# A change to a kernel

A Trainium2 kernel in raw Bass. Each change is traced through the code before it is run; then its result is given, and at the end why.

## The inputs

From the reference program:

~~~python
D_MODEL = 1024
BATCH = 1
SEQ = 256
DEPTH = 2
CHUNK = 64
MEM_LEN = 256
Q_BLOCK = 128
RMS_EPS = 1e-6
NEG_INF = -1e30
FOX_HEAD_DIM = 64
FOX_HEADS = (D_MODEL // 2) // FOX_HEAD_DIM
DIFF_QK_DIM = 64
DIFF_V_DIM = 2 * DIFF_QK_DIM
DIFF_HEADS = (D_MODEL // 2) // DIFF_V_DIM
ATTN_IN_WIDTH = 3 * FOX_HEADS * FOX_HEAD_DIM + FOX_HEADS + DIFF_HEADS * (4 * DIFF_QK_DIM + DIFF_V_DIM)
MLSTM_HEADS = 4
MLSTM_V_DIM = D_MODEL // MLSTM_HEADS
MLSTM_QK_DIM = MLSTM_V_DIM // 2
MLSTM_CONV = 4
MLSTM_IN_WIDTH = 2 * MLSTM_HEADS * MLSTM_QK_DIM + 2 * MLSTM_HEADS * MLSTM_V_DIM + 2 * MLSTM_HEADS
XATTN_HEADS = 4
XATTN_HEAD_DIM = D_MODEL // XATTN_HEADS
D_FF = 256 * math.ceil(8 * D_MODEL / 3 / 256)
FFN_CONV = 3
N_EVEN = (DEPTH + 1) // 2
N_ODD = DEPTH // 2
GRID_W = 64
CTX_LEN = 256
ROPE_BASE = 10000.0
EPS = 1e-6
MLA_HEADS = 8
MLA_NOPE = 64
MLA_ROPE = 32
MLA_QK = MLA_NOPE + MLA_ROPE
MLA_V = 64
MLA_Q_RANK = 384
MLA_KV_RANK = 256
GQA_HEADS = 8
GQA_KV_HEADS = 2
def setup_inputs(seed=0):
    out = dict(first_inputs(seed))
    for name, value in second_inputs(seed + 1).items():
        if name != "x":
            out[name + "_2"] = value
    return out
def setup_inputs(seed=0):
    import zlib
    import numpy as np
    out = dict(_drawn_inputs(seed))
    spreads = {}
    factors = {'mix_norm': 2.738,
     'xattn_norm': 8.0,
     'mem_norm': 8.0,
     'ffn_norm': 3.289,
     'diff_lk1': 8.0,
     'diff_lq2': 8.0,
     'diff_subln': 5.982,
     'mlstm_b_i': 64.0,
     'mlstm_head_norm': 8.0,
     'ffn_conv_b': 3.367,
     'final_norm': 2.994,
     'ctx_2': 3.317,
     'b_mod_2': 4.074,
     'g_norm1_2': 8.0,
     'g_norm2_2': 6.572,
     'g_cq_2': 8.0,
     'g_ckv_2': 8.0,
     'g_qn_mla_2': 8.0,
     'g_kn_mla_2': 8.0,
     'g_qn_gqa_2': 8.0,
     'g_kn_gqa_2': 8.0,
     'conv_b_2': 8.0}
    for name, (base, spread) in spreads.items():
        noise = np.random.default_rng([zlib.crc32(name.encode()), seed]).standard_normal(out[name].shape)
        drawn = base * np.exp(spread * noise) if base else spread * noise
        out[name] = __import__('jax').numpy.asarray(drawn.astype(out[name].dtype))
    for name, factor in factors.items():
        out[name] = (out[name] * factor).astype(out[name].dtype)
    return out
~~~

## The kernel

This version passes the check below. Parts that the changes do not touch are left out, as marked.

~~~python
from contextlib import ExitStack
import numpy as np
import concourse.bass as bass
from concourse import mybir
F32 = mybir.dt.float32
ALU = mybir.AluOpType
ACT = mybir.ActivationFunctionType
AX_X = mybir.AxisListType.X
P = 128
D = 1024
DK = D // P
T = 256
# ... lines 13 to 18 left out
RING = 4
# ... lines 20 to 23 left out
def wide_tiles(name, k_tiles, col, row=0):
    return [(name, row + k * P, col + n * P, P, P) for k in range(k_tiles) for n in range(4)]
def cut(tiles, size=4 * DK):
# ... lines 27 to 74 left out
def ffn_stages(s, up, down):
    tiles = []
# ... lines 77 to 84 left out
        for tiles in slabs:
# ... lines 86 to 135 left out
SUBLN_SCALE = 1.0 / (1.0 - LAMBDA_INIT) ** 2
# ... lines 137 to 143 left out
    def tick(self, sem, *label):
        self.value[sem] = self.value.get(sem, 0) + 1
        assert label not in self.found, label
        self.found[label] = (sem, self.value[sem], 0)
        if self.open is not None:
            self.open.append(label)
        return self.handles[sem], 1
# ... lines 151 to 155 left out
    def of(self, *label, turn=0, back=0):
        if self.known is None:
            return self.handles["tensor_done"], 1
        sem, value, per_turn = self.known[label]
        return self.handles[sem], value + (turn - back) * per_turn if per_turn else value
# ... lines 161 to 166 left out
        self.before = dict(self.c.value)
# ... lines 168 to 180 left out
def two_blocks(nc, x_in, mem_in, ctx_in, c_in, small_in, weights_in, mod_in, out, known):
    table, _ = slab_table()
    cols, n_small = small_columns()
    first_slab = {}
    for g, (stage, _, _) in enumerate(table):
        first_slab.setdefault(stage, g)
    with ExitStack() as ctx:
        def sb(name, shape):
            return ctx.enter_context(nc.sbuf_tensor(name, shape, F32))
# ... lines 190 to 195 left out
        tick, of = C.tick, C.of
        TD, SD, VD, GD = "tensor_done", "scalar_done", "vector_done", "gpsimd_done"
        CD, MD = "conv_done", "mod_done"
        slots = [sb(f"slot{i}", [P, SLOT_TILES * P]) for i in range(2)]
        X = sb("X", [P, DK, 2 * T])
        XN = sb("XN", [P, DK, 2 * T])
        SQ = sb("SQ", [P, DK, 2 * T])
        small = sb("small", [P, n_small])
        arena = sb("arena", [P, ARENA])
        PR = sb("probs", [P, RING, 512])
        PTR = sb("probs_t", [P, 2, 512])
        RT = sb("rms", [P, 2, 512])
        pair_min = sb("pair_min", [P, RING, 4])
        pair_sum = sb("pair_sum", [P, RING, 4])
# ... lines 210 to 215 stand in the diff
        GAIN = sb("modulated_gain", [P, 2, 2, DK, 2])
        PS = ctx.enter_context(nc.psum_tensor("PS", [P, 8, 512], F32))
        def area(at, *shape):
            n = int(np.prod(shape))
            v = arena[:, at:at + n]
            names = " ".join("abc"[:len(shape)])
            return v.rearrange(f"p ({names}) -> p {names}", **{"abc"[i]: shape[i] for i in range(1, len(shape))}) \
                if len(shape) > 1 else v
# ... lines 224 to 231 left out
        OG = area(12288, DK, T)
        H = area(0, FM, 512)
# ... lines 234 to 239 left out
        QN = area(0, 4, 512)
        QR = area(2048, 2, 512)
        KN = area(3072, 4, 512)
        KR = area(5120, 2, 512)
        KRAW = area(6144, 512)
        spare = [area(6656, 3, 512), area(17920, 3, 512)]
        SQ_GQ = [PR[:, 0:2, :], spare[1][:, 0:2, :]]
# ... lines 247 to 251 left out
        QG = area(10240, 4, 512)
        KG = area(12288, 512)
        VG = area(12800, 4, P)
        FR = area(13312, 4, 512)
        OM = area(15360, 4, 512)
        OQ = area(17408, 4, 512)
        OF = SQ[:, 0:4, :]
        CQ = area(15360, 3, 512)
        CKV = area(16896, 2, 512)
        AB = spare[0][:, 0:2, :].rearrange("p r (l e) -> p r l e", l=2)
        Y = area(0, 8, 512)
        GT = PR
# ... lines 264 to 266 left out
        def col(name, i=0, lo=0, hi=P):
            a, n = cols[name]
            assert i < n
            return small[lo:hi, a + i:a + i + 1]
        def eps_col(kind, lo=0, hi=P):
            return col("eps", EPS_OF[kind], lo, hi)
        ident = sm("identity")
# ... lines 274 to 278 left out
        def claim(pe, bank):
            for label in lent.pop(bank, []):
                pe.wait_ge(*of(*label))
        def lend(bank, *labels):
            lent[bank] = list(labels)
# ... lines 284 to 308 left out
        def tensor_norm(pe, s, units, first=0, end=None):
            for u, un in list(enumerate(units))[first:end]:
# ... lines 311 to 317 left out
                for j in pieces:
                    chunks = chunks_of(j)
                    pe.wait_ge(*(of(s, "folded", u) if j == 0 and last > 1 else of(s, "sq", u, j)))
# ... lines 321 to 326 left out
        def scalar_square(act, s, units, u, j):
            src, sq, _ = units[u]["pieces"][j]
            for label in units[u]["ready"][j]:
                act.wait_ge(*of(*label))
            act.activation(sq, src, ACT.Square).then_inc(*tick(SD, s, "sq", u, j))
        def scalar_root(act, s, units, u):
# ... lines 333 to 336 left out
            act.activation(RT[0:un["parts"], u % 2, 0:un["n"]], un["pieces"][0][2][0], ACT.Sqrt)\
                .then_inc(*tick(SD, s, "rt", u))
        def scalar_shifts(act, s, units, u):
            for j, (o, _, _, shift, _) in enumerate(units[u]["outs"]):
                if shift is not None:
                    act.wait_ge(*of(s, "scaled", u, j))
                    act.activation(o, o, ACT.Identity, bias=shift).then_inc(*tick(SD, s, "out", u, j))
        def scalar_norm(act, s, units, after=()):
            for label in after:
                act.wait_ge(*of(*label))
            for u in range(len(units) + 1):
                if u < len(units):
                    if u >= units[u]["ring"]:
                        act.wait_ge(*of(s, "rstd", u - units[u]["ring"]))
# ... lines 351 to 373 left out
        def vector_norm(dve, s, units, outs=True):
# ... lines 375 to 390 left out
            dve.tensor_scalar(w, mean, un["scale"], EPS_VALUE[un["eps"]], ALU.mult, ALU.add)\
# ... lines 392 to 403 left out
        def norm_x(s, src, dst, gain, ready, segs, shift=None, scale=1.0, span=None):
# ... lines 405 to 414 left out
        def tensor_linear(pe, s, jobs, j0=0):
# ... lines 416 to 450 left out
        def reads_linear(eng, sem, which, s, jobs, j0=0):
# ... lines 452 to 461 left out
                    op(eng).then_inc(*tick(sem, s, "read", j, r))
# ... lines 463 to 547 left out
        def w_of(s, what, i, turn, back=0):
# ... lines 549 to 756 left out
        def gpsimd_up_seven(pool, s, n, early=None):
# ... lines 758 to 769 left out
            def body(i, turn, m):
# ... lines 771 to 778 left out
                dst = H[:, m - 1, 0:n] if turn is None else H[:, bass.ds(m - 1, 1), 0:n]
# ... lines 780 to 947 left out
        def tensor_attention(pe, s, units, ready=(), midway=None):
# ... lines 949 to 965 left out
            def turn(u):
                un = units[u]
                bank = TBANK + u % 2
                claim(pe, bank)
                pe.wait_ge(*of(s, "probs", u))
                for a, b in un["blocks"]:
                    mm = pe.transpose(PS[:, bank, b:b + P], PR[:, u % RING, a:a + P], ident)
                mm.then_inc(*tick(TD, s, "turned", u))
                lend(bank, (s, "probs_t", u))
# ... lines 975 to 995 left out
        def scalar_attention(act, s, units, midway=None):
            def exps(u):
# ... lines 998 to 1009 left out
                for i, (c0, c1, _) in enumerate(un["rows"]):
                    op = act.activation(pr[:, c0:c1], src[:, c0:c1], ACT.Exp, bias=st_min[:, u % RING, i:i + 1],
                                        scale=-1.0, accum_out=st_sum[:, u % RING, i:i + 1])
# ... lines 1013 to 1028 left out
        def vector_attention(dve, s, units):
            def minima(u):
# ... lines 1031 to 1036 left out
                if un["kind"] == "mlstm":
                    if u >= RING:
                        dve.wait_ge(*of(s, "turned", u - RING))
# ... lines 1040 to 1044 left out
                if un["rows"][0][2] is not None:
                    if u >= RING:
                        dve.wait_ge(*of(s, "turned", u - RING))
# ... lines 1048 to 1057 left out
            def recip(u):
# ... lines 1059 to 1078 left out
                if un["kind"] == "minus_lambda":
                    dve.wait_ge(*of(s, "rec", u))
                    dve.tensor_scalar(rec, rec, tiny[:, 8:9], None, ALU.mult).then_inc(*tick(VD, s, "rec2", u))
            def copy_t(u):
                un = units[u]
                dve.wait_ge(*of(s, "turned", u))
# ... lines 1085 to 1104 left out
        def tensor_pairs(pe, s, units, ready, early=None, late=None):
# ... lines 1106 to 1116 left out
            def turn(u):
                un = units[u]
                for i in (1, 0):
                    claim(pe, 4 + i)
                    pe.wait_ge(*of(s, "probs", u, i))
                    for a, b in un["blocks"]:
                        mm = pe.transpose(PS[:, 4 + i, b:b + P], PR[:, 2 * (u % 2) + i, a:a + P], ident)
                    mm.then_inc(*tick(TD, s, "turned", u, i))
                    lend(4 + i, (s, "probs_t", u, i))
# ... lines 1126 to 1149 left out
        def scalar_pairs(act, s, units, early=()):
            def exps(u):
                un = units[u]
                act.wait_ge(*of(s, "min", u))
                if u >= 2:
                    act.wait_ge(*of(s, "turned", u - 2, 0))
                if u >= RING:
                    act.wait_ge(*of(s, "rec", u - RING))
                src = PS if un["rows"][0][2] is None else PR
                for i in range(2):
# ... lines 1160 to 1166 stand in the diff
                un = units[u]
                if un["out_last"]:
                    act.wait_ge(*of(s, "values", u))
                    act.activation(un["dst"], PS[:, 6 + un["out"] % 2, 0:T], ACT.Copy)\
                        .then_inc(*tick(SD, s, "out", un["out"]))
            def copy_t(u):
                act.wait_ge(*of(s, "turned", u, 1))
# ... lines 1174 to 1176 left out
                act.activation(PT[u % 2][:, 1, 0:n], PS[:, 5, 0:n], ACT.Copy).then_inc(*tick(SD, s, "probs_t", u, 1))
# ... lines 1178 to 1186 left out
        def vector_pairs(dve, s, units):
            def minima(u):
# ... lines 1189 to 1192 left out
                if units[u]["rows"][0][2] is not None:
                    if u >= 2:
                        dve.wait_ge(*of(s, "turned", u - 2, 0))
                    for i in range(2):
                        for j, (c0, c1, mask) in enumerate(units[u]["rows"]):
                            op = dve.tensor_tensor_reduce(
                                PR[:, 2 * (u % 2) + i, c0:c1], PS[:, 2 * (u % 2) + i, c0:c1], mask, 1.0, BIG, ALU.add,
                                ALU.min, pair_min[:, u % RING, i * n + j:i * n + j + 1])
                    op.then_inc(*tick(VD, s, "min", u))
                    return
# ... lines 1203 to 1209 stand in the diff
                if u >= RING:
                    for i in range(2):
                        dve.wait_ge(*of(s, "probs", u - RING, i))
                dve.reciprocal(pair_rec[:, u % RING, 0:n], pair_sum[:, u % RING, 0:n]).then_inc(*tick(VD, s, "rec", u))
                dve.wait_ge(*of(s, "rec", u))
                if units[u].get("minus_lambda"):
                    second = pair_rec[:, u % RING, n // 2:n]
                    dve.tensor_scalar(second, second, tiny[:, 8:9], None, ALU.mult).then_inc(*tick(VD, s, "rec2", u))
# ... lines 1218 to 1224 left out
            def copy_t(u):
                dve.wait_ge(*of(s, "turned", u, 0))
# ... lines 1227 to 1246 left out
        def feature_jobs(rhs, ready, n_tiles, reads, k_tiles=DK, segs=(0,), bank0=0, width=P, j0=0):
# ... lines 1248 to 1250 left out
            for j in range(n_tiles // per):
                bank = (bank0 + j) % 4
                groups = [(PS[0:width, bank, i * n:(i + 1) * n], [(width, rhs(k), ready(k)) for k in range(k_tiles)])
# ... lines 1254 to 1256 left out
        def copy_op(dst, src):
            return lambda e: e.tensor_copy(dst, src)
        def act_op(dst, src, func=ACT.Copy, **kw):
            return lambda e: e.activation(dst, src, func, **kw)
        def copies(_, bank):
            return PS[:, bank, :].rearrange("p (i t) -> p i t", i=2)
        def tensor_tokens(pe, s, lhs, token_tiles, k_tiles, halves, bank0, cols_n=512, ready=None, between=None, ring=4):
# ... lines 1264 to 1286 left out
        def reads_tokens(act, s, dsts, bank0, cols_n=512, ring=4):
            for j, dst in enumerate(dsts):
# ... lines 1289 to 1292 left out
                act.activation(dst, src, ACT.Copy).then_inc(*tick(SD, s, "tokread", j))
# ... lines 1294 to 1297 left out
        def add_norm(s, units, after=()):
            add(tensor=lambda pe: tensor_norm(pe, s, units), scalar=lambda a: scalar_norm(a, s, units, after),
                vector=lambda d: vector_norm(d, s, units), gpsimd=lambda p: gpsimd_norm(p, s, units))
        def add_linear(s, jobs, j0=0):
# ... lines 1302 to 1304 left out
        def memory_keys(q):
            groups = [(PS[:, 5, i * T:(i + 1) * T],
# ... lines 1307 to 1325 left out
        def add_tokens(s, lhs, token_tiles, k_tiles, halves, bank0, dsts, cols_n=512, ready=None, ring=4):
            add(tensor=lambda pe: tensor_tokens(pe, s, lhs, token_tiles, k_tiles, halves, bank0, cols_n, ready, ring=ring),
                scalar=lambda a: reads_tokens(a, s, dsts, bank0, cols_n, ring))
        def add_attention(s, units, ready=(), midway=(None, None)):
# ... lines 1330 to 1333 left out
        def add_pairs(s, units, ready=(), early=(None, ()), late=None):
# ... lines 1335 to 1337 left out
        def add_ffn(s, block, segs, norm, gate=None, aside=None, halves=None):
            n = T * len(segs)
            early = block == "b"
# ... lines 1341 to 1365 left out
        def add_out(s, rhs, ready, k_tiles, segs, gate=None, needs=None, then=None, mod=None):
            def reads(j, bank):
# ... lines 1368 to 1404 left out
        def add_out_halves(s, rhs, ready, k_tiles, last, gate, norms, x_at, part=seg, seven=None):
# ... lines 1406 to 1408 left out
            bank_of = lambda m: {6: 3, 7: 1}[m] if seven else m % 4
# ... lines 1410 to 1494 left out
        def half_norms(s, gain, before, shift=None):
# ... lines 1496 to 1576 left out
        def lstm_units():
            units = []
            for h in range(4):
# ... lines 1580 to 1589 left out
                bias = [tiny[:, 16 + 4 * i + h:17 + 4 * i + h] for i in range(2)]
# ... lines 1591 to 1598 left out
        def vector_start(dve):
            dve.wait_ge(sems["loaded_rest"], 16)
            dve.memset(tiny[:, 63:64], 0.0).then_inc(sems[CD], PAIRS)
            C.value[CD] = PAIRS
            dve.memset(tiny[:, 62:63], 0.0).then_inc(sems[MD], 1)
            C.value[MD] = 1
# ... lines 1605 to 1614 stand in the diff
            dve.wait_ge(*of("lambda", "difference"))
            dve.tensor_scalar(tiny[:, 8:9], tiny[:, 4:5], -LAMBDA_INIT, None, ALU.add)\
                .then_inc(*tick(VD, "lambda", "ready"))
        def tensor_start(pe):
# ... lines 1619 to 1623 left out
        def scalar_start(act):
            act.wait_ge(sems["loaded_rest"], 16)
            act.wait_ge(*of("lambda", "sums"))
            act.activation(tiny[:, 2:4], PS[:, 5, 0:2], ACT.Exp).then_inc(*tick(SD, "lambda", "exps"))
# ... lines 1628 to 1630 left out
        for l in range(2):
            mixnorm = norm_x(f"mixnorm{l}", X, XN, lambda m, g, l=l: col(f"mix_norm{l}", m), prev_ready, [0])
            if l == 0:
# ... lines 1634 to 1642 left out
                def vector_mem_gain(dve):
                    dve.wait_ge(sems["loaded_mem"], 16)
                    for m in range(DK):
                        dve.tensor_scalar(MEMG[:, m, :], MEM[:, m, :], col("mem_norm0", m), None, ALU.mult)\
                            .then_inc(*tick(VD, "memnorm", "gain", m))
                def vector_mem_rstd(dve):
                    dve.wait_ge(*of("memnorm", "rstd", 0))
# ... lines 1650 to 1678 left out
            if l == 0:
                fw = sm("fox_w").rearrange("p (k h) -> p k h", k=DK)
                gates = dict(bank=4, groups=[(PS[0:8, 4, 0:T], [(fw[:, k, :], xn(k), ready(k)) for k in range(DK)])],
                             reads=[("vector", lambda e: e.tensor_scalar(rows[0:8, 3, :], PS[0:8, 4, 0:T],
# ... lines 1683 to 1703 left out
                un = [dict(pieces=[(O1[:, 4 + h, :], SQ[:, h, 0:T], [SQ[:, h, 0:T]])], parts=P, ones=ones, n=T,
                           scale=SUBLN_SCALE / P, eps="subln", ring=4, spare=OG[:, h, :], ready=[[("fox", "out", 4 + h)]],
# ... lines 1706 to 1715 left out
            else:
# ... lines 1717 to 1768 left out
                def lstm_reads(j, bank):
                    out_ = []
                    for i in range(2):
                        m = 2 * j + i
                        dst = SQ[:, m, 0:T]
                        out_.append(("scalar", act_op(dst, PS[:, bank, i * T:(i + 1) * T], ACT.Copy,
                                                      scale=tap(m, 3))))
# ... lines 1776 to 1795 left out
                def scalar_silu(act):
                    for m in range(0, 8, 2):
                        act.wait_ge(*of("lstmconv", 0, m + 1))
                        dst = (Q1 if m < 4 else K1)[:, m % 4:m % 4 + 2, :]
# ... lines 1800 to 1823 left out
                un = [dict(pieces=[(O1[:, 2 * h:2 * h + 2, :], SQ[:, 2 * h:2 * h + 2, 0:T],
                                    [SQ[:, 2 * h, 0:T], SQ[:, 2 * h + 1, 0:T]])], parts=P, ones=ones, n=T,
                           scale=1.0 / 256, eps="plain", ring=4, spare=Q1[:, 4 + h, :],
# ... lines 1827 to 1842 left out
                def gpsimd_headnorm(pool, un=un):
                    for h in range(4):
                        pool.wait_ge(*of("headnorm", "rstd", h))
# ... lines 1846 to 1889 left out
        for l in range(2):
# ... lines 1891 to 1911 left out
            order = (1, 0) if l == 0 else (0, 1)
            norm_of = ["bnorm0", "bnorm_ctx"] if l == 0 else ["bnorm1x", "bnorm1c"]
            def tensor_kv(pe, s=s, jobs=jobs, order=order, norm_of=norm_of, inside=l == 0):
                w = next_tiles(pe, 4 * DK)
                for g in order:
                    for j in range(4):
# ... lines 1918 to 1933 left out
                        if g == order[1]:
                            lend(j, *[(s, "read", j, r) for r in range(len(jobs[j]["reads"]))])
            add(tensor=tensor_kv, scalar=lambda a, s=s, jobs=jobs: reads_linear(a, SD, "scalar", s, jobs),
                vector=lambda d, s=s, jobs=jobs: reads_linear(d, VD, "vector", s, jobs))
            add_tokens(s, lambda k, t: XN[:, k, t * P:(t + 1) * P], 4, DK, 1, 0,
# ... lines 1939 to 1947 stand in the diff
            else:
                jobs = []
                for j in range(6):
                    tiles = [[0, 1], [2], [3, 4], [5, 6], [7, 8], [9, 10]][j]
                    bank = j % 4
                    groups = [(PS[:, bank, i * T:(i + 1) * T], [(P, xq(k), None) for k in range(DK)])
                              for i in range(len(tiles))]
                    t0, n = tiles[0], len(tiles)
# ... lines 1956 to 1970 stand in the diff
                pe.wait_ge(*of(*ready))
                pe.matmul(PS[:, bank, 0:T], rot, ap[:, 0:T], start=True, stop=True).then_inc(*tick(TD, ro, "rot", name))
                lend(bank, (ro, "sin", name))
            def gpsimd_cos(pool, name, ap, cs, ro=ro):
                pool.wait_ge(*of(ro, "rot", name))
                pool.tensor_tensor(ap[:, 0:T], ap[:, 0:T], cs, ALU.mult).then_inc(*tick(GD, ro, "cos", name))
            def vector_sin(dve, name, tmp, sn, bank, before=None, ro=ro):
                if before:
                    dve.wait_ge(*of(ro, "done", before))
                dve.wait_ge(*of(ro, "rot", name))
                dve.tensor_tensor(tmp, PS[:, bank, 0:T], sn, ALU.mult).then_inc(*tick(VD, ro, "sin", name))
            def gpsimd_done(pool, name, ap, tmp, ro=ro):
                pool.wait_ge(*of(ro, "sin", name))
# ... lines 1984 to 1988 left out
            add_norm_aside(f"kvnorm{l}", [dict(
                pieces=[(CKV, SQ[:, 0:2, :], [SQ[:, 0, :], SQ[:, 1, :]])], parts=P, ones=ones, n=512,
                scale=1.0 / 256, eps="plain", ring=2, ready=[[(f"kv{l}", "read", 1, 0)]],
# ... lines 1992 to 1994 left out
            add(gpsimd=lambda p, cos=gpsimd_cos, done=gpsimd_done, m=rope_m, t=kr_tmp: (cos(p, "KRAW", KRAW, m[1]),
                                                                                        done(p, "KRAW", KRAW, t)),
                vector=lambda d, sin=vector_sin, m=rope_m, t=kr_tmp: sin(d, "KRAW", t, m[2], 5))
            add_norm_aside(f"qnorm{l}", [dict(
                pieces=[(CQ[:, :, 0:nq], SQ[:, 2:5, 0:nq], [SQ[:, i, 0:nq] for i in (2, 3, 4)])], parts=P,
                ones=ones, n=nq, scale=1.0 / 384, eps="plain", ring=2, ready=[[q_read(0), q_read(1), q_read(2)]],
# ... lines 2001 to 2013 stand in the diff
                pe.wait_ge(*of(f"kvnorm{l}", "out", 0, 0))
                pe.wait_ge(*of(f"kvnorm{l}", "out", 0, 1))
                for m in range(4):
                    claim(pe, m)
# ... lines 2018 to 2024 left out
                for h in range(6):
                    claim(pe, h % 4)
                    for k in range(3):
                        mm = pe.matmul(PS[:, h % 4, 0:nq], next_tiles(pe), CQ[:, k, 0:nq], start=k == 0, stop=k == 2)
# ... lines 2029 to 2038 stand in the diff
                        act.activation(KN[:, m, :], PS[:, m, :], ACT.Copy).then_inc(*tick(SD, s, "kread", m))
                reads_tokens(act, s, [VA[:, t, :] for t in range(4)], 0)
                for m in range(4):
# ... lines 2042 to 2050 stand in the diff
                    op.then_inc(*tick(VD, hn, "unused_set"))
                for m in range(0, 4, 2):
                    dve.wait_ge(*of(s, "k", m))
# ... lines 2054 to 2060 stand in the diff
                return sm("pick_halves")[:, 6 - 2 * i:38 - 2 * i] if name == "halves" else \
                    sm("pick_quarters")[:, 4 - 4 * i:36 - 4 * i] if name == "quarters" else \
                    sm("pick_all")[:, 8 * i:8 * i + 32]
            stat_groups = [
                [(pick("all", 0), SQ_KR, 512, (f"kv{l}", "read", 2, 0))]
# ... lines 2066 to 2072 stand in the diff
                    stat_groups[g].insert(0, (pick("all", 1), SQ_KR, 512, (f"kv{l}", "read", 2, 0)))
            def tensor_stat(pe, hn=hn, stat_groups=stat_groups, nq=nq):
                claim(pe, STAT)
                if nq < 512:
                    pe.wait_ge(*of(hn, "unused_set"))
                for i in range(7):
                    for g, terms in enumerate(stat_groups):
                        if i < len(terms):
                            lhs, sq, n, label = terms[i]
# ... lines 2082 to 2084 left out
                mm.then_inc(*tick(TD, hn, "stat"))
                lend(STAT, (hn, "w"))
            def scalar_stat(act, hn=hn):
                act.wait_ge(*of(hn, "w"))
                act.activation(RST, WST, ACT.Sqrt).then_inc(*tick(SD, hn, "rt"))
            def vector_stat(dve, hn=hn):
                dve.wait_ge(*of(hn, "stat"))
                dve.tensor_scalar(WST, PS[:, STAT, :], sm("stat")[:, 0:1], sm("stat")[:, 1:2], ALU.mult, ALU.add)\
# ... lines 2093 to 2097 left out
                dve.tensor_tensor(WST, IST, RST, ALU.mult).then_inc(*tick(VD, hn, "t"))
                dve.wait_ge(*of(hn, "t"))
                dve.scalar_tensor_tensor(out=RST, in0=RST, scalar=-0.5, in1=WST, op0=ALU.mult, op1=ALU.mult)\
                    .then_inc(*tick(VD, hn, "rt*t"))
                dve.wait_ge(*of(hn, "rt*t"))
                dve.scalar_tensor_tensor(out=RST, in0=RST, scalar=1.5, in1=WST, op0=ALU.add, op1=ALU.mult)\
# ... lines 2104 to 2125 stand in the diff
                g, _, _, _, heads, _, _, _ = tiles[name, t]
                each = P // heads
                claim(pe, bank)
                pe.wait_ge(*of(hn, "rstd"))
                for i in range(heads):
                    mm = pe.matmul(PS[each * i:each * (i + 1), bank, 0:n], select(32 * g + heads * t + i, each), RST[:, 0:n],
                                   start=True, stop=True, skip_group_check=True)
                mm.then_inc(*tick(TD, hn, "spread", name, t))
                lend(bank, (hn, "out", name, t))
            def vector_out(dve, name, t, hn=hn, ro=ro, tiles=tiles, bank_of=bank_of):
                g, dst, src, n, _, _, gain, _ = tiles[name, t]
                if name == "KR" and t == 0:
                    dve.wait_ge(*of(ro, "done", "KRAW"))
                dve.wait_ge(*of(hn, "spread", name, t))
                dve.scalar_tensor_tensor(out=dst, in0=src, scalar=gain, in1=PS[:, bank_of["S", name, t], 0:n],
                                         op0=ALU.mult, op1=ALU.mult).then_inc(*tick(VD, hn, "out", name, t))
# ... lines 2142 to 2144 left out
            fu = [(g, g4) for g in segs for g4 in range(4)]
# ... lines 2146 to 2169 left out
            def scalar_four(act, u, s4=s4, fu=fu):
                if u < len(fu):
# ... lines 2172 to 2174 left out
                    act.activation(AB[:, u % 2, :, :], PS[:, 4 + u % 2, :].rearrange("p (l e) -> p l e", l=2),
                                   ACT.Copy).then_inc(*tick(SD, s4, "ab", u))
                if 1 <= u <= len(fu):
                    g, g4 = fu[u - 1]
# ... lines 2179 to 2213 stand in the diff
            def gpsimd_heads(pool, tiles=tiles, ropes=ropes, cos=gpsimd_cos, done=gpsimd_done):
                for r, name in enumerate(ropes):
                    cos(pool, name, tiles[name][1], tiles[name][7][1])
                    if r:
                        done(pool, ropes[r - 1], tiles[ropes[r - 1]][1], SIN[(r - 1) % 4])
                done(pool, ropes[-1], tiles[ropes[-1]][1], SIN[(len(ropes) - 1) % 4])
# ... lines 2220 to 2230 left out
            for fam in range(2):
                for t in range(4):
# ... lines 2233 to 2240 left out
                    for g in segs:
                        dst = (OM if fam == 0 else OQ)[:, t, seg[g]]
                        if g == 0:
                            for qt in range(2):
                                sc = score_terms(parts, qt * P, 0, 512, 0)
# ... lines 2246 to 2251 stand in the diff
                            sc = [x for j, (c0, c1) in enumerate(FULL)
                                  for x in score_terms(parts, T + j * P, T, 2 * T, c0)]
# ... lines 2254 to 2259 stand in the diff
                          (f"kv{l}", "tokread", 3)]
            def tensor_four_last(pe, fu=fu, four=tensor_four):
                four(pe, len(fu) - 1)
                four(pe, len(fu))
            scalar_four_last = [lambda a, u=len(fu) - 1 + i, four=scalar_four: four(a, u) for i in range(2)]
            s = f"merge{l}"
            steps = [(t, b) for t in range(4) for b in range(3)]
# ... lines 2267 to 2348 left out
            def scalar_merge(act, s=s, l=l, nq=nq, hq=hq, n_units=len(units)):
                act.wait_ge(*of(f"batt{l}", "turned", n_units - 1, 0))
                def sigmoid(j, src):
                    if j >= 4:
                        act.wait_ge(*of(s, "sum" if steps[j // 2 - 2][1] else "gated", j - 4))
                    act.activation(GT[:, j % 4, 0:nq], src, ACT.Sigmoid).then_inc(*tick(SD, s, "sig", j))
# ... lines 2355 to 2357 left out
                for u in range(1, len(steps)):
                    if l == 0 and u == 2:
                        act.wait_ge(sems["loaded_c"], 16 * 3)
                        act.activation(LATEC, LATEC, ACT.Silu).then_inc(*tick(SD, "late_silu"))
# ... lines 2362 to 2364 left out
                    act.activation(P1C[:, 0:hq], PS[:, BA, 0:hq], ACT.Copy).then_inc(*tick(SD, s, "p1_copied", u))
# ... lines 2366 to 2369 left out
            def vector_merge(dve, s=s, l=l, nq=nq, hq=hq, fu=fu, n_units=len(units), slot_of=merge_slot,
# ... lines 2371 to 2374 left out
                dve.wait_ge(*of(f"four{l}", "b", len(fu) - 1))
# ... lines 2376 to 2381 left out
                for u, (t, b) in enumerate(steps):
# ... lines 2383 to 2415 left out
                    for i in range(2):
# ... lines 2417 to 2419 left out
                        dst = Y[:, 2 * t + i, 0:nq] if b == 0 else GT[:, j % 4, 0:nq]
# ... lines 2421 to 2631 left out
    for _, tiles, at in table:
# ... lines 2633 to 2657 left out
def small_array(inp):
# ... lines 2659 to 2697 left out
    halves, quarters, every = np.zeros((P, 6 + 32)), np.zeros((P, 4 + 32)), np.zeros((P, 40))
# ... lines 2699 to 2704 left out
    stat = np.ones((P, 2))
    for g, (scale, kind) in enumerate(((1 / MLA_QK, "plain"), (1.0, "q_mla"), (1.0, "q_gqa"), (1 / GQA, "plain"))):
# ... lines 2707 to 2742 left out
    for _ in range(2):
# ... lines 2744 to 2753 left out
~~~

## The check

Each version is built for the chip and then run in the instruction-level simulator with its race detector on. The run must end, and the outputs must be finite and agree with the reference within bounds. A version can fail by a data race, a semaphore race, a deadlock, NaN or inf, wrong values, a read of memory that it has not written, or a refusal by the build. The simulator fills memory that was never written with NaN and refuses most reads of bytes that still belong to an earlier tile. The race detector takes semaphore waits and drains, with what follows from them, as order. Queue order serves between TensorE's matmuls and transposes, except in the row-tile case below; on another engine it does not order a compute instruction's write after an earlier compute instruction's read, whatever the distance. It also counts as data races, when nothing orders them, two engines on one PSUM bank and 32-partition quadrant, reads included; two matmuls from different row tiles of one tiling mode into one bank and quadrant; and two Pool instructions in which different Q7 cores both read or both write the same 16 partitions, the cores being counted from each operand's start partition. A wait on an engine's compute instruction covers its earlier compute instructions. Most reads of SBUF or PSUM bytes last written under another tensor's name are refused, padding included.

## Change 1, to the kernel above

~~~diff
--- before.py
+++ after.py
@@ -210,6 +210,7 @@
         pair_rec = sb("pair_rec", [P, RING, 4])
         st_min, st_sum, st_rec = [t[:, :, 0:2] for t in (pair_min, pair_sum, pair_rec)]
         tiny = sb("tiny", [P, 64])
+        QRST = sb("query_rstd", [P, 4, 2, 8])
         rows = arena[0:8, 14336:14336 + 8 * T].rearrange("p (r t) -> p r t", r=8)
         row_of = lambda r: arena[:, 14336 + r * T:14336 + r * T + T]
         MOD = sb("modulation", [P, 2, 48, 2])
@@ -1160,7 +1161,8 @@
                     for j, (c0, c1, _) in enumerate(un["rows"]):
                         r = i * len(un["rows"]) + j
                         op = act.activation(PR[:, 2 * (u % 2) + i, c0:c1], src[:, 2 * (u % 2) + i, c0:c1], ACT.Exp,
-                                            bias=pair_min[:, u % RING, r:r + 1], scale=-1.0,
+                                            bias=pair_min[:, u % RING, r:r + 1],
+                                            scale=un["rstd"][:, j, i:i + 1] if "rstd" in un else -1.0,
                                             accum_out=pair_sum[:, u % RING, r:r + 1])
                 op.then_inc(*tick(SD, s, "exp", u))
             def output(u):
@@ -1203,7 +1205,12 @@
                 src = PS[:, 2 * (u % 2):2 * (u % 2) + 2, :]
                 if n == 2:
                     src = src.rearrange("p b (r k) -> p (b r) k", r=2)
-                dve.tensor_reduce(pair_min[:, u % RING, 0:2 * n], src, AX_X, ALU.min).then_inc(*tick(VD, s, "min", u))
+                top = pair_min[:, u % RING, 0:2 * n]
+                dve.tensor_reduce(top, src, AX_X, ALU.max).then_inc(*tick(VD, s, "max", u))
+                dve.wait_ge(*of(s, "max", u))
+                top = top.rearrange("p (i j) -> p i j", i=2)
+                dve.scalar_tensor_tensor(out=top, in0=top, scalar=-1.0, in1=units[u]["rstd"].rearrange("p j i -> p i j"),
+                                         op0=ALU.mult, op1=ALU.mult).then_inc(*tick(VD, s, "min", u))
             def recip(u):
                 n = 2 * len(units[u]["rows"])
                 dve.wait_ge(*of(s, "exp", u))
@@ -1605,10 +1612,6 @@
             a = cols["diff_l"][0]
             dve.tensor_tensor(tiny[:, 0:2], small[:, a:a + 2], small[:, a + 2:a + 4], ALU.mult)\
                 .then_inc(*tick(VD, "lambda", "products"))
-            for l in range(2):
-                for i, (n, j) in enumerate((("qn_mla", 0), ("qn_mla", 1), ("qn_gqa", 0))):
-                    dve.tensor_scalar(tiny[:, 40 + 3 * l + i:41 + 3 * l + i], col(f"g_{n}{l}", j), -1.0, None,
-                                      ALU.mult).then_inc(*tick(VD, "neg_gain", l, i))
             dve.wait_ge(*of("lambda", "exps"))
             dve.tensor_tensor(tiny[:, 4:5], tiny[:, 3:4], tiny[:, 2:3], ALU.subtract)\
                 .then_inc(*tick(VD, "lambda", "difference"))
@@ -1939,9 +1942,15 @@
                        [VG[:, t, :] for t in range(4)], cols_n=P)
             s = f"q{l}"
             qseg = [0, 1] if l == 0 else [0]
+            def query_reads(dst, sq, src, l):
+                gain = col(f"g_qn_gqa{l}", 0)
+                return [("vector", lambda dve: dve.tensor_scalar(dst, src, gain, None, ALU.mult)),
+                        ("scalar", act_op(sq, src, ACT.Square))]
             if l == 0:
-                def q_reads(j, bank):
-                    dst = CQ[:, j, :] if j < 3 else QG[:, j - 3, :] if j < 7 else FR[:, j - 7, :]
+                def q_reads(j, bank, l=l):
+                    if 3 <= j < 7:
+                        return query_reads(QG[:, j - 3, :], SQ_GQ[(j - 3) // 2][:, (j - 3) % 2, :], PS[:, bank, :], l)
+                    dst = CQ[:, j, :] if j < 3 else FR[:, j - 7, :]
                     return [("scalar", act_op(dst, PS[:, bank, :]))] if j % 2 else \
                         [("vector", copy_op(dst, PS[:, bank, :]))]
                 jobs = feature_jobs(xq, lambda k: None, 11, q_reads, segs=qseg)
@@ -1956,15 +1965,16 @@
                     dst = CQ[:, t0:t0 + n, 0:T] if t0 < 3 else QG[:, t0 - 3:t0 - 3 + n, 0:T] if t0 < 7 else \
                         FR[:, t0 - 7:t0 - 7 + n, 0:T]
                     src = PS[:, bank, 0:n * T].rearrange("p (i t) -> p i t", t=T)
-                    jobs.append(dict(bank=bank, groups=groups, reads=[
-                        ("scalar", act_op(dst, src)) if j % 2 else ("vector", copy_op(dst, src))]))
+                    jobs.append(dict(bank=bank, groups=groups, reads=query_reads(
+                        dst, SQ_GQ[(t0 - 3) // 2][:, :, 0:T], src, l) if 3 <= t0 < 7 else [
+                            ("scalar", act_op(dst, src)) if j % 2 else ("vector", copy_op(dst, src))]))
             q_read = lambda t, s=s, l=l: (s, "read", t if l == 0 else [0, 0, 1][t], 0)
             cq_jobs = 3 if l == 0 else 2
             hn, ro = f"hn{l}", f"rope{l}"
             rope_m = [sm("rot_mla")] + [sm("rope_mla")[:, i * T:(i + 1) * T] for i in range(2)]
             rope_g = [sm("rot_gqa")] + [sm("rope_gqa")[:, i * T:(i + 1) * T] for i in range(2)]
             kg, kn = col(f"g_kn_gqa{l}"), col(f"g_kn_mla{l}", 0)
-            qn, qr, qg = [tiny[:, 40 + 3 * l + i:41 + 3 * l + i] for i in range(3)]
+            qn, qr, qg = [col(f"g_{n}{l}", i) for n, i in (("qn_mla", 0), ("qn_mla", 1), ("qn_gqa", 0))]
             gqa_job = [3, 4, 5, 6] if l == 0 else [2, 2, 3, 3]
             def tensor_rot(pe, name, ap, rot, bank, ready, ro=ro):
                 claim(pe, bank)
@@ -2001,13 +2011,9 @@
                 outs=[(CQ[:, i, 0:nq], CQ[:, i, 0:nq], col(f"g_cq{l}", i), None, slice(0, nq))
                       for i in range(3)])], jobs[cq_jobs])
             add_linear(s, jobs[cq_jobs:], cq_jobs)
-            def scalar_squares_early(act, l=l, hn=hn, nq=nq, gqa_job=gqa_job):
+            def scalar_squares_early(act, l=l, hn=hn):
                 act.wait_ge(*of(f"kv{l}", "read", 3, 0))
                 act.activation(SQ_KG, KG, ACT.Square).then_inc(*tick(SD, hn, "sq", "KG"))
-                for i in range(2):
-                    act.wait_ge(*of(f"q{l}", "read", gqa_job[2 * i + 1], 0))
-                    act.activation(SQ_GQ[i][:, :, 0:nq], QG[:, 2 * i:2 * i + 2, 0:nq], ACT.Square)\
-                        .then_inc(*tick(SD, hn, "sq", "QG", i))
             add(scalar=scalar_squares_early)
             s = f"low{l}"
             def tensor_low(pe, s=s, l=l, nq=nq):
@@ -2029,10 +2035,10 @@
                         if k < 2:
                             used(mm)
                     finish(mm, s, "q", h)
-                    lend(h % 4, (s, "qread", h))
+                    lend(h % 4, (s, "qread", h), (f"hn{l}", "sq", "Q", h))
             q_dst = [QN[:, h, 0:nq] for h in range(4)] + [QR[:, h, 0:nq] for h in range(2)]
             q_sq = [a[:, 0:nq] for a in SQ_QN + SQ_QR]
-            def scalar_low(act, s=s, nq=nq, hn=hn, q_dst=q_dst, q_sq=q_sq):
+            def scalar_low(act, s=s, nq=nq, hn=hn, q_sq=q_sq):
                 for m in range(4):
                     if m % 2:
                         act.wait_ge(*of(s, "k", m))
@@ -2042,9 +2048,9 @@
                     act.wait_ge(*of(s, "kread", m))
                     act.activation(SQ_KN[m], KN[:, m, :], ACT.Square).then_inc(*tick(SD, hn, "sq", "KN", m))
                 for h in range(6):
-                    act.wait_ge(*of(s, "qread", h))
-                    act.activation(q_sq[h], q_dst[h], ACT.Square).then_inc(*tick(SD, hn, "sq", "Q", h))
-            def vector_low(dve, s=s, l=l, nq=nq, q_dst=q_dst, hn=hn):
+                    act.wait_ge(*of(s, "q", h))
+                    act.activation(q_sq[h], PS[:, h % 4, 0:nq], ACT.Square).then_inc(*tick(SD, hn, "sq", "Q", h))
+            def vector_low(dve, s=s, l=l, nq=nq, q_dst=q_dst, hn=hn, qn=qn, qr=qr):
                 if nq < 512:
                     for g in (1, 2):
                         op = dve.memset(PS[32 * g:32 * g + 32, 7, nq:512], 1.0)
@@ -2054,7 +2060,8 @@
                     dve.tensor_copy(KN[:, m, :], PS[:, m, :]).then_inc(*tick(VD, s, "kread", m))
                 for h in range(6):
                     dve.wait_ge(*of(s, "q", h))
-                    dve.tensor_copy(q_dst[h], PS[:, h % 4, 0:nq]).then_inc(*tick(VD, s, "qread", h))
+                    dve.tensor_scalar(q_dst[h], PS[:, h % 4, 0:nq], qn if h < 4 else qr, None, ALU.mult)\
+                        .then_inc(*tick(VD, s, "qread", h))
             add(tensor=tensor_low, scalar=scalar_low, vector=vector_low)
             STAT, RST, WST, IST = 7, RT[:, 1, :], PTR[:, 0, :], PTR[:, 1, :]
             def pick(name, i):
@@ -2066,7 +2073,7 @@
                 + [(pick("halves", i), SQ_KN[i], 512, (hn, "sq", "KN", i)) for i in range(4)],
                 [(pick("halves", i), SQ_QN[i][:, 0:nq], nq, (hn, "sq", "Q", i)) for i in range(4)]
                 + [(pick("quarters", i), SQ_QR[i][:, 0:nq], nq, (hn, "sq", "Q", 4 + i)) for i in range(2)],
-                [(pick("halves", i), SQ_GQ[i // 2][:, i % 2, 0:nq], nq, (hn, "sq", "QG", i // 2)) for i in range(4)],
+                [(pick("halves", i), SQ_GQ[i // 2][:, i % 2, 0:nq], nq, (f"q{l}", "read", gqa_job[i], 1)) for i in range(4)],
                 [(pick("halves", 0), SQ_KG, 512, (hn, "sq", "KG"))]]
             if nq < 512:
                 for g in (1, 2):
@@ -2104,22 +2111,35 @@
                     .then_inc(*tick(VD, hn, "rstd"))
             tiles = {("KG", 0): (3, KG, KG, 512, 2, 0, kg, rope_g)}
             for t in range(4):
-                tiles["QG", t] = (2, QG[:, t, 0:nq], QG[:, t, 0:nq], nq, 2, t, qg, rope_g)
-                tiles["QN", t] = (1, QN[:, t, 0:nq], QN[:, t, 0:nq], nq, 2, t, qn, None)
+                tiles["QG", t] = (2, QG[:, t, 0:nq], None, nq, 2, t, None, rope_g)
                 tiles["KN", t] = (0, KN[:, t, :], KN[:, t, :], 512, 2, t, kn, None)
             for t in range(2):
-                tiles["QR", t] = (1, QR[:, t, 0:nq], QR[:, t, 0:nq], nq, 4, t, qr, rope_m)
+                tiles["QR", t] = (1, QR[:, t, 0:nq], None, nq, 4, t, None, rope_m)
                 tiles["KR", t] = (0, KR[:, t, :], KRAW, 512, 4, t, 1.0, None)
-            order = [("S", "KG", 0), ("S", "QG", 0), ("S", "QR", 0), ("S", "KR", 0), ("four",),
-                     ("S", "QG", 1), ("S", "QR", 1), ("S", "KR", 1),
-                     ("R", "KG", 0), ("R", "QG", 0), ("R", "QR", 0), ("four",),
-                     ("S", "QG", 2), ("S", "KN", 0), ("S", "QN", 0), ("R", "QG", 1), ("R", "QR", 1), ("four",),
-                     ("S", "QG", 3), ("S", "KN", 1), ("S", "QN", 1), ("R", "QG", 2), ("four",),
-                     ("S", "KN", 2), ("S", "QN", 2), ("R", "QG", 3), ("four",), ("S", "KN", 3), ("S", "QN", 3)]
-            tasks = [o for o in order if o[0] != "four"]
-            bank_of = {o: u % 4 for u, o in enumerate(tasks)}
+            early = [("R", "QG", 0), ("R", "QG", 1), ("four",), ("R", "QG", 2), ("R", "QG", 3)]
+            middle = [("four",), ("R", "QR", 0), ("four",), ("R", "QR", 1), ("four",)]
+            order = [("S", "KG", 0), ("S", "KR", 0), ("S", "KR", 1), ("turn",), ("four",),
+                     ("S", "KN", 0), ("R", "KG", 0), ("S", "KN", 1), ("four",), ("S", "KN", 2), ("four",), ("S", "KN", 3)]
+            tasks = [o for o in early + middle + order if o[0] != "four"]
+            bank_of = {o: (u + 2) % 4 for u, o in enumerate(tasks)}
             ropes = [o[1:] for o in tasks if o[0] == "R"]
-            SIN = [SQ[:, 4 + i, 0:T] for i in range(4)]
+            SIN = [area(15360 + T * i, T) for i in range(4)]
+            raw_of = lambda name, t, l=l, gqa_job=gqa_job: (f"q{l}", "read", gqa_job[t], 0) if name == "QG" else \
+                (f"low{l}", "qread", 4 + t) if name == "QR" else (f"hn{l}", "out", "KG", 0)
+            def tensor_turn(pe, hn=hn, bank_of=bank_of, nq=nq):
+                bank = bank_of["turn",]
+                claim(pe, bank)
+                pe.wait_ge(*of(hn, "rstd"))
+                for i in range(nq // P):
+                    mm = pe.transpose(PS[:, bank, i * P:(i + 1) * P], RST[:, i * P:(i + 1) * P], ident)
+                mm.then_inc(*tick(TD, hn, "turn"))
+                lend(bank, (hn, "turned"))
+            def vector_turn(dve, hn=hn, bank_of=bank_of, nq=nq):
+                n = nq // P
+                src = PS[:, bank_of["turn",], 0:nq].rearrange("p (i g r) -> p i g r", g=4, r=32)
+                dve.wait_ge(*of(hn, "turn"))
+                dve.tensor_copy(QRST[:, 0:n], src[:, :, 1:3, 0:8]).then_inc(*tick(VD, hn, "turned"))
+                dve.wait_ge(*of(hn, "turned"))
             def tensor_spread(pe, name, t, hn=hn, tiles=tiles, bank_of=bank_of):
                 bank = bank_of["S", name, t]
                 n = tiles[name, t][3]
@@ -2179,35 +2199,40 @@
                     act.wait_ge(*of(s4, "b", u - 1))
                     act.activation(OF[:, g4, seg[g]], PS[:, 6 + (u - 1) % 2, 0:T], ACT.Copy)\
                         .then_inc(*tick(SD, s4, "out", u - 1))
-            lead = 4 if l == 0 else 3
-            def tensor_heads(pe, l=l, fu=fu, order=order, tiles=tiles, bank_of=bank_of, stat=tensor_stat, hn=hn,
-                             spread=tensor_spread, four=tensor_four, rot=tensor_rot, lead=lead):
-                four(pe, 0)
+            def tensor_heads(pe, fu=fu, early=early, middle=middle, order=order, tiles=tiles, bank_of=bank_of,
+                             stat=tensor_stat, spread=tensor_spread, four=tensor_four, rot=tensor_rot, turn=tensor_turn,
+                             raw_of=raw_of):
+                u = 0
+                def steps(part, u):
+                    for o in part:
+                        if o[0] == "S":
+                            spread(pe, *o[1:])
+                        elif o[0] == "turn":
+                            turn(pe)
+                        elif o[0] == "R":
+                            rot(pe, o[1:], tiles[o[1:]][1], tiles[o[1:]][7][0], bank_of[o], raw_of(*o[1:]))
+                        elif u < len(fu) - 1:
+                            four(pe, u)
+                            u += 1
+                    return u
+                u = steps(early, 0)
                 stat(pe)
-                for u in range(1, lead):
-                    four(pe, u)
-                u = lead
-                for o in order:
-                    if o[0] == "S":
-                        spread(pe, *o[1:])
-                    elif o[0] == "R":
-                        _, dst, _, _, _, _, _, rope = tiles[o[1:]]
-                        rot(pe, o[1:], dst, rope[0], bank_of[o], (hn, "out") + o[1:])
-                    elif u < len(fu) - 1:
-                        four(pe, u)
-                        u += 1
+                u = steps(order, steps(middle, u))
                 assert u == len(fu) - 1
             def scalar_heads(act, fu=fu, stat=scalar_stat, four=scalar_four):
                 four(act, 0)
                 stat(act)
                 for u in range(1, len(fu) - 1):
                     four(act, u)
-            def vector_heads(dve, tasks=tasks, tiles=tiles, bank_of=bank_of, ropes=ropes, stat=vector_stat,
-                             out=vector_out, sin=vector_sin):
-                stat(dve)
-                for o in tasks:
+            def vector_heads(dve, early=early, tasks=tasks, tiles=tiles, bank_of=bank_of, ropes=ropes, stat=vector_stat,
+                             out=vector_out, sin=vector_sin, turn=vector_turn):
+                for i, o in enumerate(tasks):
+                    if i == len(early) - 1:
+                        stat(dve)
                     if o[0] == "S":
                         out(dve, *o[1:])
+                    elif o[0] == "turn":
+                        turn(dve)
                     else:
                         r = ropes.index(o[1:])
                         sin(dve, o[1:], SIN[r % 4], tiles[o[1:]][7][2], bank_of[o], ropes[r - 4] if r >= 4 else None)
@@ -2246,6 +2271,7 @@
                                 vals = [(i, 64 * i, 64 * i + 64, qt * P, (qt + 1) * P, v(kt, i), kt * P, kt == 0, kt == 3)
                                         for kt in range(4) for i in range(2)]
                                 units.append(dict(scores=sc, rows=[(0, 512, None)],
+                                                  rstd=QRST[:, qt:qt + 1, fam, 2 * t:2 * t + 2],
                                                   blocks=[(b * P, b * P) for b in range(4)], values=vals, out=n_out,
                                                   out_first=qt == 0, out_last=qt == 1, dst=dst))
                         else:
@@ -2254,6 +2280,7 @@
                             vals = [(i, 64 * i, 64 * i + 64, 0, T, v(2 + kt, i), kt * T, kt == 0, kt == 1)
                                     for kt in range(2) for i in range(2)]
                             units.append(dict(scores=sc, rows=[(c0, c1, None) for c0, c1 in FULL], blocks=FULL_BLOCKS,
+                                              rstd=QRST[:, 2:4, fam, 2 * t:2 * t + 2],
                                               values=vals, out=n_out, out_first=True, out_last=True, dst=dst))
                         n_out += 1
             pair_ready = [(ro, "done", ropes[-1]), (hn, "out", *tasks[-1][1:]), (f"low{l}", "tokread", 3),
~~~

### Trace

1. The hunks in order.
- @210: new SBUF tensor `QRST` [128, 4, 2, 8].
- @1160: the Exp in `scalar_pairs` takes `scale=un["rstd"][:, j, i:i + 1]` when the unit has it.
- @1203: unmasked `minima` becomes max, wait, then a multiply by -1 and `rstd`; new label "max".
- @1605: the negated gains in `tiny[:, 40:46]` go.
- @1939, @1956: `query_reads` gives the GQA query jobs two reads of one PSUM bank, one "vector", one "scalar".
- @1956: `qn, qr, qg` come from `small`.
- @2001: the QG squares leave `scalar_squares_early`, with their waits on `(q{l}, "read", ..., 0)`.
- @2029 to @2054: `lend(h % 4, ...)` gains a label; `scalar_low` squares from `PS[:, h % 4]`; `vector_low` scales from the same bank.
- @2066: stat group 2 waits on `(q{l}, "read", gqa_job[i], 1)`.
- @2104: new task order, `bank_of`, `SIN` in the arena, `tensor_turn`, `vector_turn`.
- @2179: `tensor_heads` and `vector_heads` reordered.
- @2246, @2254: units gain `rstd` views of `QRST`.

2. `query_reads`, layer 0. `feature_jobs` prints `bank = (bank0 + j) % 4` with `bank0=0`; if the left-out `per` is 1, jobs 3 to 6 use banks 3, 0, 1, 2. For job 3 VectorE runs `dve.tensor_scalar(dst, src, gain, None, ALU.mult)` and ScalarE runs `act_op(sq, src, ACT.Square)`, both with `src = PS[:, bank, :]`, all four quadrants. Does one wait on the other? The waits of `reads_linear` (lines 452 to 461) are left out, so this place is not decided here. Layer 1 repeats it for jobs 2 and 3 on banks 2 and 3.

3. The low-rank query reads, TensorE side. For h = 0 to 5, `tensor_low` runs `claim(pe, h % 4)`, three matmuls into `PS[:, h % 4, 0:nq]`, then `finish(mm, s, "q", h)`. Banks are 0, 1, 2, 3, 0, 1. At h = 4 the claim of bank 0 waits on both `(s, "qread", 0)` and `("hn{l}", "sq", "Q", 0)`, so the matmul follows both readers. h = 5 does the same on bank 1. The write-after-read side is closed by the widened `lend`.

4. The same reads, reader against reader. Does anything order the two readers of bank h % 4?
- VectorE: `dve.wait_ge(*of(s, "q", h))`, then `dve.tensor_scalar(q_dst[h], PS[:, h % 4, 0:nq], ...)`.
- ScalarE: `act.wait_ge(*of(s, "q", h))`, then `act.activation(q_sq[h], PS[:, h % 4, 0:nq], ACT.Square)`.
- The removed line `act.wait_ge(*of(s, "qread", h))` was the wait of ScalarE on VectorE in this loop, and ScalarE then read SBUF.

5. Is there an indirect order for h = 0? ScalarE's earlier printed waits on VectorE are `(s, "kread", m)`, m = 0 and 2. Those ticks sit on the K copies, which stand before the q loop in `vector_low`, so they do not cover `qread` 0. Both loop bodies are printed whole, and neither holds another wait. TensorE's "q" 0 is ticked before either read can start, so it carries no order between them.

6. Middle and last trips. For h = 2, bank 2: both engines wait on "q" 2 only. For h = 5, bank 1: "q" 5 follows `qread` 1 and `sq Q 1` through the claim, which orders the new readers after the old ones. It does not order `qread` 5 against `sq Q 5`. Could a later trip order an earlier pair? "q" 4 follows both h = 0 reads, which leaves them unordered with each other. The Trainium skill, page "PSUM — Partial Sum Buffer", states that a ScalarE read and a VectorE read of one bank and quadrant at once collide, and the check counts that pair as a data race. Six such pairs stand per layer, on partitions 0 to 127.

7. Build legality of the new operands. `tensor_scalar` has one PSUM input and an SBUF pointer scalar. The new `scalar_tensor_tensor` has `top` and `rstd` both in SBUF from partition 0. With n = 1, `top` is [128, 2, 1] and `rstd` [128, 1, 2] rearranges to [128, 2, 1]; with n = 2 both are [128, 2, 2]. The Exp scale is a [128, 1] SBUF pointer. The transposes write fp32, 128 columns each, at most 4 × 128 = 512 columns, one bank. `QRST` adds 64 × 4 = 256 bytes per partition; the total cannot be formed.

8. Build assertions. "four" entries number 1 + 3 + 3 = 7. In layer 0 the old code gave lead 4 and `len(fu) - 1` = 7 for two segments, so u reaches 7. In layer 1 lead 3 matches `len(fu) - 1` = 3, and the guard `u < len(fu) - 1` stops u at 3. Label ("read", j, 1) exists because those jobs now have two reads. "max" and "turn" are new labels under `s` and `hn`; `(hn, "turned")` differs from `(batt, "turned", u, i)`.

9. Banks and deadlock in the heads. Tasks 0 to 13 get banks 2, 3, 0, 1, 2, 3, 0, 1, 2, 3, 0, 1, 2, 3; "turn" is task 9, bank 3. `len(early) - 1` = 4, so VectorE runs four sines, then `stat`, then QR 0. TensorE runs four rotations, then `stat`, in matching order. `ropes` is QG 0 to 3, QR 0, QR 1, KG. The sine of QR 0 waits on done of QG 0, which Pool issues after cos of QG 1; that needs only rot QG 1. No cycle appears in the printed waits.

10. `SIN` at arena 15360 to 16383 overlays `CQ[:, 0:2]`. The first sine waits on rot QG 0, which TensorE issues after the q matmuls that read `CQ`; a wait on an engine's compute instruction covers its earlier compute instructions. The last SIN read is before `(ro, "done", ropes[-1])`, which `pair_ready` names before `OM` is used.

11. `QRST`. `vector_turn` writes `QRST[:, 0:n]`, n = 4 or 2, after waiting on "turn", then waits on "turned", which covers VectorE's own reads. Layer 1 units with g = 0 read rows 0 and 1 only. ScalarE's Exp waits on "min", ticked later on VectorE. Values: bias = -max × rstd and scale = rstd give exp(rstd × (s - max)), which fits the un-negated gains.

12. Weighing. Steps 4 to 6 show two engines reading one PSUM bank with no wait between them, in printed lines, on every schedule. Step 2 may hold the same fault earlier, in the q0 stage; it would fail the same way. No refusal, cycle or unwritten read was found ahead of it. The forecast is a data race on a PSUM bank, at the latest on bank 0 at h = 0 of `low0`.

Verdict before the run: it fails with a data race (chance of passing: 3 in 100).

### Result

The version failed with a data race.

~~~text
PsumBankConflict: PSUM bank conflict (core 0): DVE READ(PS) and the earlier Activation READ(PS) both use PSUM bank 3, partitions 0-31, and nothing orders them: the earlier instruction is Activation instruction #424 and engine DVE is only synchronized with Activation instructions through #423.
Prior Instruction I-9225 : ACT Activation wait:S[tensor_done]>=453 out=[dt.float32@probs_set:[[2048, 128], [1, 512]]] in=[dt.float32@PS_set+1536:[[4096, 128], [1, 512]], 0, 1, 0] func=ActivationFunctionType.Square  update:S[scalar_done]++1
Current Instruction I-12801 : DVE TensorScalarPtr wait:S[tensor_done]>=453 out=[dt.float32@arena_set+10240:[[19456, 128], [1, 512]]] in=[dt.float32@PS_set+1536:[[4096, 128], [1, 512]], dt.float32@small_set+1417:[[4938, 128], [1, 1]]] op0=AluOpType.mult reverse0=False op1=AluOpType.bypass reverse1=False apply_transpose=False is_tensor_scalar_addr=False is_scalar_tensor_tensor=False is_tensor_tensor_scan=False negate_second_output=False  update:S[vector_done]++1
  Fi
~~~

## Trying a fix

The message, cut after "Fi", names the place that step 2 left undecided: job 3 of `q0`. Activation #424 squares bank 3 (`PS` + 1536) into `probs`, which is `SQ_GQ[0]`; the DVE `TensorScalarPtr` reads the same bank into `arena` + 10240, which is `QG[:, 0, :]`. Both wait only for tensor_done >= 453, and DVE is synchronized with Activation through #423, so neither read follows the other. The two entries returned by `query_reads` set it off. The repair tried here orders the two reads, the square after its job's vector read; squaring `QG` instead would include the gain. A wait inside the scalar entry serves both layers. Steps 4 to 6 found the same slip in `scalar_low`; there the wait for `qread` h returns.

~~~diff
--- before.py
+++ after.py
@@ -1943,12 +1943,15 @@
             s = f"q{l}"
             qseg = [0, 1] if l == 0 else [0]
-            def query_reads(dst, sq, src, l):
+            def query_reads(j, dst, sq, src, l):
                 gain = col(f"g_qn_gqa{l}", 0)
+                def square(act):
+                    act.wait_ge(*of(f"q{l}", "read", j, 0))
+                    return act.activation(sq, src, ACT.Square)
                 return [("vector", lambda dve: dve.tensor_scalar(dst, src, gain, None, ALU.mult)),
-                        ("scalar", act_op(sq, src, ACT.Square))]
+                        ("scalar", square)]
             if l == 0:
                 def q_reads(j, bank, l=l):
                     if 3 <= j < 7:
-                        return query_reads(QG[:, j - 3, :], SQ_GQ[(j - 3) // 2][:, (j - 3) % 2, :], PS[:, bank, :], l)
+                        return query_reads(j, QG[:, j - 3, :], SQ_GQ[(j - 3) // 2][:, (j - 3) % 2, :], PS[:, bank, :], l)
                     dst = CQ[:, j, :] if j < 3 else FR[:, j - 7, :]
                     return [("scalar", act_op(dst, PS[:, bank, :]))] if j % 2 else \
@@ -1967,5 +1970,5 @@
                     src = PS[:, bank, 0:n * T].rearrange("p (i t) -> p i t", t=T)
                     jobs.append(dict(bank=bank, groups=groups, reads=query_reads(
-                        dst, SQ_GQ[(t0 - 3) // 2][:, :, 0:T], src, l) if 3 <= t0 < 7 else [
+                        j, dst, SQ_GQ[(t0 - 3) // 2][:, :, 0:T], src, l) if 3 <= t0 < 7 else [
                             ("scalar", act_op(dst, src)) if j % 2 else ("vector", copy_op(dst, src))]))
             q_read = lambda t, s=s, l=l: (s, "read", t if l == 0 else [0, 0, 1][t], 0)
@@ -2049,5 +2052,5 @@
                     act.activation(SQ_KN[m], KN[:, m, :], ACT.Square).then_inc(*tick(SD, hn, "sq", "KN", m))
                 for h in range(6):
-                    act.wait_ge(*of(s, "q", h))
+                    act.wait_ge(*of(s, "qread", h))
                     act.activation(q_sq[h], PS[:, h % 4, 0:nq], ACT.Square).then_inc(*tick(SD, hn, "sq", "Q", h))
             def vector_low(dve, s=s, l=l, nq=nq, q_dst=q_dst, hn=hn, qn=qn, qr=qr):
~~~

Each square now waits for the vector read of its own bank, and that read waits for the matmuls, so matmul, vector read and square form one chain in both layers and in all six trips of `scalar_low`. No printed vector read waits on a later square, so no cycle is seen. The risk lies in the left-out body of `reads_linear`, and in a second fault in the reordered heads, which the run had not reached. A pass is more likely than not. Chance of passing: 77 in 100.

The patched version passed the check.

The completed run confirms that every pair of reads that the check tests is now ordered, in the q stages and in `scalar_low`; the patched version was not run on a chip. The patch cures the fault: each square follows its vector read. It gives up the overlap of the two reads, which the bank forbids. The `scalar_low` hunk was not tested alone, so no run shows its race. In the widened `lend`, `qread` is now implied by the square's label.

## Why change 1 failed

The Trainium skill, page "PSUM — Partial Sum Buffer", gives the rule: two engines on one bank and quadrant at once collide, reads included. A shared wait on the matmul orders neither reader against the other. Before the change each of these jobs had one reader of its bank, and ScalarE squared the SBUF copy after a wait on a read that filled it.

A chip would be harmed when the reads overlap: that page reports status 1004 and mostly wrong data for colliding readers (not run).

The trace in hindsight. The outcome was reached through the second fault, not the reported pair. Steps 4 to 6 decided it from the reads of `PS[:, h % 4, 0:nq]`; no run shows that race, but the patched version orders those reads too. Step 2 named job 3, bank 3 and both instructions, then left them open because `reads_linear` is left out; step 12 allowed that they come first. The message settles it. Step 9 miscounts the tasks: `early`, `middle` and `order` hold 4 + 2 + 9 = 15, so they run from 0 to 14, and task 14, the spread of KN 3, takes bank 0; the banks it lists are right and the verdict does not rest on the count. Step 2 took `per` equal to 1 as a condition, which bank 3 and the 512-column read fit, though the line that sets `per` is left out. Step 8 inferred `len(fu)`; the completed build bears out its assertion. Steps 3 and 10 leaned on the left-out `finish` and `gpsimd_done` lines.

To carry over. When a change adds an engine's access to a PSUM bank, as here where a read moves from an SBUF copy back to PSUM, list every engine that uses the same 32-partition quadrants of that bank. For each two of them, find the wait, or the chain of waits, that orders one access after the other. A shared wait on the matmul, or a wider `lend`, does not order the readers.
